# A change to a kernel

A Trainium2 kernel in raw Bass. Each change is traced through the code before it is run; then its result is given, and at the end why.

## The inputs

From the reference program:

~~~python
D_MODEL = 1024
BATCH = 1
SEQ = 512
DEPTH = 1
D_MIX = D_MODEL
D_REC = D_MIX // 2
D_ATT = D_MIX - D_REC
N_LRU_BLOCKS = 8
LRU_BLOCK = D_REC // N_LRU_BLOCKS
LRU_C = 8.0
CONV_WIDTH = 4
HEAD_DIM = 64
N_HEADS = D_ATT // HEAD_DIM
DILATED_PATTERNS = ((128, 1), (512, 4), (2048, 16))
ROPE_THETA = 10000.0
NORM_EPS = 1e-6
NEG_INF = -1e30
D_IN_PROJ = 2 * D_REC + 4 * D_ATT
SPLIT_IDX = (D_REC, 2 * D_REC, 2 * D_REC + D_ATT, 2 * D_REC + 2 * D_ATT, 2 * D_REC + 3 * D_ATT)
DEPTH_2 = 2
GRID_W = 64
CTX_LEN = 256
Q_BLOCK = 128
EPS = 1e-6
N_MOD = 6
A_HEADS = D_MODEL // 256
A_VDIM = 2 * HEAD_DIM
B_HEADS = D_MODEL // 128
B_KV_HEADS = B_HEADS // 4
B_GROUP = B_HEADS // B_KV_HEADS
A_Q = A_HEADS * 2 * HEAD_DIM
A_K = A_HEADS * 2 * HEAD_DIM
A_V = A_HEADS * A_VDIM
B_Q = B_HEADS * HEAD_DIM
B_K = B_KV_HEADS * HEAD_DIM
B_V = B_KV_HEADS * HEAD_DIM
EVEN_SPLITS = [A_Q, A_Q + A_K, A_Q + A_K + A_V, A_Q + A_K + A_V + B_Q, A_Q + A_K + A_V + B_Q + B_K]
MLA_NOPE = 64
def setup_inputs(seed=0):
    out = dict(first_inputs(seed))
    for name, value in second_inputs(seed + 1).items():
        if name != "x":
            out[name + "_2"] = value
    return out
def setup_inputs(seed=0):
    import zlib
    import numpy as np
    out = dict(_drawn_inputs(seed))
    spreads = {}
    factors = {'conv_b': 4.05,
     'b_rg_a': 8.0,
     'b_rg_x': 8.0,
     'b_ada_2': 4.578,
     'norm_mix_2': 3.808,
     'a_qk_norm_2': 6.244,
     'diff_lambda_2': 4.528,
     'a_subln_2': 2.972,
     'b_qk_norm_2': 8.0,
     'mla_q_norm_2': 8.0,
     'mla_kv_norm_2': 5.1,
     'mla_qk_norm_2': 8.0}
    for name, (base, spread) in spreads.items():
        noise = np.random.default_rng([zlib.crc32(name.encode()), seed]).standard_normal(out[name].shape)
        drawn = base * np.exp(spread * noise) if base else spread * noise
        out[name] = __import__('jax').numpy.asarray(drawn.astype(out[name].dtype))
    for name, factor in factors.items():
        out[name] = (out[name] * factor).astype(out[name].dtype)
    return out
~~~

## The kernel

This version passes the check below. Parts that the changes do not touch are left out, as marked.

~~~python
from contextlib import ExitStack
import numpy as np
import concourse.bass as bass
from concourse import mybir
ALU = mybir.AluOpType
ACT = mybir.ActivationFunctionType
F32 = mybir.dt.float32
FR = mybir.dt.float32r
I32 = mybir.dt.int32
U32 = mybir.dt.uint32
AX = mybir.AxisListType.X
D = 1024
# ... lines 13 to 86 left out
    def wait_ge(self, name, *key):
        if name == "read":
            b, v = self.c.bank[key]
            name = f"read{b}"
        elif name == "full":
            name = f"full{self.c.bank[key][0]}"
            v = self.c.value(name, key)
        else:
            v = self.c.value(name, key)
        if self.seen.get(name, 0) < v:
            self.e.wait_ge(self.c.sem(name), v)
            self.seen[name] = v
# ... lines 99 to 111 left out
def program(nc, T, out, known):
    ctx = ExitStack()
    with ctx:
        C = Counts(nc, ctx, known)
        v, s, g, pe, sp = nc.vector, nc.scalar, nc.gpsimd, nc.tensor, nc.sync
        V, S, G, P, Q = (Engine("V", v, C), Engine("S", s, C), Engine("G", g, C), Engine("P", pe, C),
                         Engine("Q", sp, C))
        K = Banks(P, C)
        arena = nc.sbuf_tensor("AR", [128, 207 * 256], F32)
        AR = arena.__enter__()
        arena.__exit__(None, None, None)
        ctx.enter_context(nc.sbuf_tensor("gap0", [128, 15280], F32))
        RQ = ctx.enter_context(nc.sbuf_tensor("RQ", [128, 512], FR))
        ctx.enter_context(nc.sbuf_tensor("gap2", [128, 336], F32))
        RK = []
        for j in range(6):
            ctx.enter_context(nc.sbuf_tensor(f"gapk{j}", [128, 512], F32))
            RK.append(ctx.enter_context(nc.sbuf_tensor(f"RK{j}", [128, 512], FR)))
# ... lines 130 to 144 left out
        GB = [AR[:, (24 + 4 * i) * 256:(28 + 4 * i) * 256] for i in range(4)] + [AR[:, 103 * 256:107 * 256]]
        MS = Region(40, 4)
        RB0, RB1 = (AR[:, (44 + 4 * i) * 256:(48 + 4 * i) * 256] for i in range(2))
        M = Region(52, 11)
        XN0, H0, F0 = 63 * 256, 87 * 256, 111 * 256
# ... lines 150 to 153 left out
        HT6 = AR[:, H0:H0 + 24 * 256].rearrange("p (c t) -> p c t", c=8)
        HT4 = AR[:, H0:H0 + 16 * 256].rearrange("p (c t) -> p c t", c=8)
# ... lines 156 to 168 left out
        rows, rowsc = AR[0:NROWS - 24, H0:H0 + 128], AR[0:24, H0 + 256:H0 + 384]
        WAX = AR[:, H0 + 4096:H0 + 5120].rearrange("p (a c n) -> p a c n", a=2, c=4)
        pos_i = AR[0:4, H0 + 5120:H0 + 5248].bitcast(I32)
        pos_f = AR[0:4, H0 + 5248:H0 + 5376]
        dlam = AR[:, H0 + 5376:H0 + 5632]
        COL = M.take(NROWS)
        brows = AR[0:48, H0 + 128:H0 + 256]
        prows = AR[0:6, F0 + 8192:F0 + 9216]
        sl = AR[:, H0 + 5632:H0 + 5888].rearrange("p (k m) -> p k m", m=32)
# ... lines 178 to 197 left out
        def add(key, src, shape, slot):
            LOAD_AT[key] = (slot, len(users[slot]), shape)
            users[slot].append(key)
            LOADS.append((key, src))
        def cyc(key, src, shape, slots):
            n = rr[tuple(slots)] = rr.get(tuple(slots), -1) + 1
# ... lines 204 to 210 stand in the diff
                for h in hs:
# ... lines 212 to 219 stand in the diff
                if (nm, l) == ("down", 0):
                    src = src.rearrange("(s p c) n -> p s (c n)", s=2, c=2)
                else:
                    src = src.rearrange("(p c) n -> p (c n)", c=4)
                cyc((nm, l, e, h), src, (4, 1024), ten if l else eight)
        def expert_loads(l):
            expert_load("gate", l, 0)
            for e in range(16):
                expert_load("up", l, e)
                if e < 15:
                    expert_load("gate", l, e + 1)
                expert_load("down", l, e)
        ada_loads(-1, [0, 1], two + [2, 3])
        for i in range(6):
            colchunk(("win", i), T["w_in"][0], i * 512, i * 512 + 512, two)
        ada_loads(-1, [2], two)
        ada_loads(0, [0, 1, 2], two)
        colchunk(("wout", 0), T["w_out"][0], 0, 512, [2])
# ... lines 238 to 249 stand in the diff
        ada_loads(1, [3], [6, 2], (0,))
        for i in range(2):
            colchunk(("outo", i), T["w_out_odd_2"][0], i * 512, i * 512 + 512, two)
        ada_loads(1, [3], [6, 2], (1,))
        ada_loads(1, [4], [3, 7])
        expert_loads(1)
        def weight(key):
            slot, _, (k, n) = LOAD_AT[key]
            return SLOT[slot][:, 0:k * n].rearrange("p (c n) -> p c n", c=k)
        def weight_wait(e, key):
            e.wait_ge(f"w{LOAD_AT[key][0]}", key)
        def slot_freed(e, slot, key):
            kind = key[0]
            if kind == "ada":
                e.wait_ge("full", "ada", key[1], key[2], key[3])
# ... lines 265 to 270 left out
            elif kind == "oute":
                e.wait_ge("full", "oute", key[1], 5)
# ... lines 273 to 304 left out
        ADA_NO = {a: i for i, a in enumerate(ADA)}
        BIAS_ROW = [a for a in ADA if a[1] in (2, 5)]
        BIAS_COL = [a for a in ADA if a[1] in (0, 1)]
        BIAS_PERM = [a for a in ADA if a[1] in (3, 4)]
        def ada_groups(l, j):
            if l < 0:
# ... lines 311 to 324 stand in the diff
            if (l, j) == (1, 5):
                Q.wait_ge("rb0", 1)
            if n:
                Q.wait_ge("read", "ada", *BIAS_ROW[n - 1], 1)
# ... lines 329 to 334 left out
        def pe_ada_mm(l, j, h, b, k0=0, k1=8):
            if k0 == 0:
                K.fill(b, "ada", l, j, h)
                weight_wait(P, ("ada", l, j, h))
                P.wait_ge("silu", "c" if l < 0 else "c2")
            w = weight(("ada", l, j, h))
            for k in range(k0, k1):
                c0 = 32 * (k % 4)
                m = pe.matmul(bank(b)[c0:c0 + 32, :], (sl if l < 0 else sl2)[:, k, :], w[:, k, :], start=(k < 4),
                              stop=(k >= 4), tile_position=(0, c0))
            if k1 == 8:
                m.then_inc(*K.full("ada", l, j, h))
        def pe_ada_end(l, j, b, b2=None):
            P.wait_ge("d2", "x")
            P.wait_ge("read", "ada", l, j, 0)
            P.wait_ge("read", "ada", l, j, 1)
            if j in (2, 5):
                for n, (gi, si, np_) in enumerate(ada_groups(l, j)):
                    for h in range(2):
                        b_ = K.fill(b2 if b2 and h else b, "adab", l, j, gi, h)
                        pe.matmul(bank(b_)[0:np_, :], sel[:, 128 * si:128 * si + np_], row_mem(l, j)[:, 512 * h:512 * h + 512],
                                  start=True, stop=True).then_inc(*K.full("adab", l, j, gi, h))
            else:
                for hf, b_ in enumerate((b, b2)):
                    K.fill(b_, "adat", l, j, hf)
                    for k in range(4 * hf, 4 * hf + 4):
                        m = pe.transpose(bank(b_)[:, 128 * (k % 4):128 * (k % 4) + 128],
                                         row_mem(l, j)[:, perm(k) if j > 2 else slice(128 * k, 128 * k + 128)], ident)
# ... lines 363 to 369 stand in the diff
            V.wait_ge("full", "ada", l, j, h)
            src, dst = bank(V.bank_of(("ada", l, j, h))), row_mem(l, j)[:, 512 * h:512 * h + 512]
            if j in (2, 5):
                V.wait_ge("bias", l, j)
                v.tensor_tensor(dst, RB0[:, 512 * h:512 * h + 512], src, ALU.add).then_inc(*V.read("ada", l, j, h))
            else:
                v.tensor_copy(dst, src).then_inc(*V.read("ada", l, j, h))
        def dve_ada_end(l, j):
            Mm = 1 if l < 0 else 2
            if j in (2, 5):
                for gi, si, np_ in ada_groups(l, j):
                    for h in range(2):
                        dst = GB[gi][0:np_, 512 * h:512 * h + 512]
                        V.wait_ge("full", "adab", l, j, gi, h)
                        src = bank(V.bank_of(("adab", l, j, gi, h)))[0:np_, :]
                        if l < 0:
                            V.wait_ge("d2", "x")
                            v.tensor_tensor(dst, src, dst, ALU.mult).then_inc(*V.read("adab", l, j, gi, h))
                        else:
                            v.tensor_copy(dst, src).then_inc(*V.read("adab", l, j, gi, h))
                return
            if (l, j) in ((0, 0), (0, 1)):
                V.wait_ge("read", "hT", "n1", 7, 0)
            if (l, j) in ((1, 0), (1, 1)):
                V.wait_ge("read", "hT", "ne", 7, 0)
                V.wait_ge("read", "hT", "nc", 7, 0)
            if (l, j) in ((1, 3), (1, 4)):
                V.wait_ge("x0T", 15)
            V.wait_ge("read", "bcol")
            V.wait_ge("read", "pcol")
            bcol_ = PCOL[:, :, BIAS_PERM.index((l, j))] if j > 2 else BCOL[:, BIAS_COL.index((l, j)), :]
            for hf in range(2):
                V.wait_ge("full", "adat", l, j, hf)
                v.tensor_reduce(MC[j][:, 4 * hf:4 * hf + 4, 0:Mm],
                                bank(V.bank_of(("adat", l, j, hf))).rearrange("p (k g m) -> p k m g", k=4, g=4)[:, :, 0:Mm, :],
                                AX, ALU.add).then_inc(*V.read("adat", l, j, hf))
            for hf in range(2):
                V.wait_ge("read", "adat", l, j, hf)
            v.tensor_tensor(MC[j][:, :, 0:Mm], MC[j][:, :, 0:Mm], bcol_.unsqueeze(2).broadcast_to([128, 8, Mm]), ALU.add)\
                .then_inc(*V.up("mcol", l, j))
            if j in (1, 4):
                gcol = PCOL[:, :, 4 + l] if j == 4 else col("norm_pre", 0, 8) if l < 0 else col("norm_mix_2", 8 * l, 8)
                V.wait_ge("mcol", l, j)
                for m_ in range(Mm):
                    v.scalar_tensor_tensor(MG[j][:, :, m_], MC[j][:, :, m_], 1.0, gcol, ALU.add, ALU.mult)\
                        .then_inc(*V.up("mod", l, j, m_))
        def pe_ada(l, j, b):
            pe_ada_mm(l, j, 0, b)
            pe_ada_mm(l, j, 1, 13 - b)
            pe_ada_end(l, j, b, 13 - b)
        def dve_ada(l, j):
            dve_ada_row(l, j, 0)
            dve_ada_row(l, j, 1)
            dve_ada_end(l, j)
        NORM = {"n1": (X, XN6, 4, 0, -1, (0, 1)), "nc": (CX, XN6[:, 4:6, :], 2, 4, 0, (0, 1)),
                "ne": (X, XN6, 4, 0, 0, (0, 1)), "m0": (XALL, XN6, 6, 0, 0, (3, 4)),
                "no": (XALL, XN6, 6, 0, 1, (0, 1)), "m1": (XALL, XN6, 4, 0, 1, (3, 4))}
        HTP = {"n1": [(0, 4, 0)], "nc": [(4, 2, 1)], "ne": [(0, 4, 0)], "m0": [(0, 4, 0), (4, 2, 1)],
# ... lines 428 to 431 left out
        def act_norm(tag):
            src, xn, nt = NORM[tag][0:3]
            for j in range(nt):
                junk = xn[:, j, :]
                if tag in ("m0", "m1"):
                    junk = AR[:, H0 + 5120:H0 + 6144]
                    S.wait_ge("res", MLAST[NORM[tag][4]], OUTP[MLAST[NORM[tag][4]]] + j)
                    if j:
                        S.wait_ge("sq", tag, j - 1)
                if tag == "no":
                    S.wait_ge(f"xr{j}", 0)
                if tag == "n1":
                    S.wait_ge(f"dx{j}", 0)
                s.activation(junk, src[:, j, :], ACT.Square, accum_out=SSQ[tag][:, j:j + 1])\
# ... lines 446 to 453 stand in the diff
        def dve_norm(tag, behind_first=None):
            src, xn, nt = NORM[tag][0:3]
            V.wait_ge("sq", tag, nt - 1)
            dve_rstd_a(tag, SSQ[tag], 1.0 / D)
            dve_rstd_b(tag)
            V.wait_ge("rs", tag)
            for j in range(0, nt, 2):
                v.tensor_scalar(xn[:, j, :], src[:, j, :], RS[tag][1][:, j:j + 1], None, ALU.mult)\
                    .then_inc(*V.up("xn_v", tag, j))
                if j == 0 and behind_first:
                    behind_first()
# ... lines 465 to 475 left out
        def pe_hT(tag, behind=None, chunks=(0, 8)):
            n = chunks[0] * len(HTP[tag])
            xn_wait(P, tag)
            for c in range(*chunks):
                for pi, (j0, nj, m_) in enumerate(HTP[tag]):
                    b = K.fill(((4, 5, 2, 3) if tag in ("m0", "m1") else (4, 5, 6, 7))[n % 4], "hT", tag, c, pi)
                    n += 1
                    for j in range(nj):
                        m = pe.transpose(bank(b)[:, 128 * j:128 * j + 128],
                                         XN6[:, j0 + j, perm(c) if tag in ("m0", "m1") else
# ... lines 486 to 495 left out
        def dve_hT(tag):
# ... lines 497 to 499 left out
            for c in range(8):
                for pi, (j0, nj, m_) in enumerate(HTP[tag]):
# ... lines 502 to 507 left out
        def act_hT(tag):
# ... lines 509 to 511 left out
            for c in range(8):
                for pi, (j0, nj, m_) in enumerate(HTP[tag]):
# ... lines 514 to 521 left out
        class Attn:
            def __init__(self, tag, units, Pb, Pt, masked=False, fill=(), fills=None, Rb=None):
                self.tag, self.units, self.Pb, self.Pt, self.masked = tag, units, Pb, Pt, masked
                self.Rb = Rb
                self.mx, self.den, self.rd = st(16), st(8), st(8)
                self.mixed = bool(units[-1].get("mix"))
                n = len(units)
                rest, self.fill = list(fill), []
                for i in range(n):
                    k = -(-len(rest) // (n - i))
                    self.fill.append(rest[:k])
                    rest = rest[k:]
                if fills is not None:
                    self.fill = [fills.get(i, []) for i in range(n)]
                for i, u in enumerate(units):
                    r_ = u.get("row")
                    if r_ is not None:
                        uses = qp_use[r_]
                        u["cell"] = QP[r_][len(uses) % 2]
                        n_ = 256 * r_ + 128 * (len(uses) % 2)
                        u["cellr"] = RQ[:, n_:n_ + 128]
                        u["cell_before"] = uses[-2] if len(uses) >= 2 else None
                        uses.append((tag, i))
        def pool_attn(A):
            for i, u in enumerate(A.units):
# ... lines 547 to 552 left out
        def pe_scores(A, i):
# ... lines 554 to 563 left out
            if u.get("khl"):
                at = 0
                for n0, n1, *parts in u["khl"]:
                    for n_, kk_ in enumerate(parts):
# ... lines 568 to 589 left out
        def pe_attn(A, fill=None):
            n = len(A.units)
            for step in range(n + 4):
                if step < n:
                    pe_scores(A, step)
                i = step - 2
                if 0 <= i < n and not A.units[i].get("skip"):
                    pe_turn_p(A, i)
                i = step - 3
                if 0 <= i < n and not A.units[i].get("skip"):
                    u = A.units[i]
                    nn = u["nk"] // 128
                    b = K.fill(6 + (i // 2 if A.mixed else i) % 2, "pv", A.tag, i)
                    P.wait_ge("read", "tr", A.tag, i)
                    u["vready"](P)
                    ptc = A.Pt[i % len(A.Pt)]
                    for k in range(nn):
                        m = pe.matmul(bank(b)[:, 0:128], ptc[:, 128 * k:128 * k + 128], u["v"](k), start=(k == 0),
                                      stop=(k == nn - 1))
                    m.then_inc(*K.full("pv", A.tag, i))
                i = step - 4
                if 0 <= i < n:
                    for it in A.fill[i]:
                        fill(it)
        def act_exp(A, i):
# ... lines 615 to 622 left out
            if i >= 8:
                S.wait_ge("rd", A.tag, i - 8 + (i % 2 == 0 and A.Rb is not None))
# ... lines 625 to 628 left out
        def act_attn(A, fill=None):
            n = len(A.units)
            for step in range(n + 4):
                i = step - 1
                if A.mixed and 0 <= i < n and A.units[i].get("mix"):
                    pc = A.Pb[i % len(A.Pb)]
                    S.wait_ge("mixr", A.tag, i)
                    S.wait_ge("read", "sc", A.tag, i)
                    s.activation(pc[:, 0:A.units[i]["nk"]], pc[:, 0:A.units[i]["nk"]], ACT.Copy,
                                 scale=A.rd[:, i % 8:i % 8 + 1]).then_inc(*S.up("mixs", A.tag, i))
                if step < n:
                    act_exp(A, step)
                i = step - 2
                if 0 <= i < n and i % 2 == 0 and not A.units[i].get("skip"):
                    nk = A.units[i]["nk"]
                    if i >= len(A.Pt):
                        S.wait_ge("full", "pv", A.tag, i - len(A.Pt))
                    S.wait_ge("full", "tr", A.tag, i)
                    s.copy(A.Pt[i % len(A.Pt)][:, 0:nk], psf[:, 2048:2048 + nk]).then_inc(*S.read("tr", A.tag, i))
                i = step - 4
                if 0 <= i < n:
                    for it in A.fill[i]:
                        fill(it)
        def dve_max(A, i):
            u = A.units[i]
            nk, p0 = u["nk"], 2 * (i % 2)
            nm = A.mx[:, i % 8:i % 8 + 1]
# ... lines 656 to 659 left out
            if A.masked:
# ... lines 661 to 666 left out
                v.tensor_scalar(nm, nm, -1.0, None, ALU.mult).then_inc(*V.up("mx", A.tag, i))
            else:
                v.tensor_reduce(nm, sc_, AX, ALU.max, negate=True).then_inc(*V.up("mx", A.tag, i))
# ... lines 670 to 677 left out
        def dve_attn(A, fill=None):
            n = len(A.units)
            for step in range(n + 4):
# ... lines 681 to 695 left out
                if 0 <= i < n and i % 2 and not A.units[i].get("skip"):
                    nk = A.units[i]["nk"]
                    k = i - (len(A.Pt) if not A.mixed else 2 * len(A.Pt))
                    if not A.mixed and i >= len(A.Pt):
                        V.wait_ge("full", "pv", A.tag, i - len(A.Pt))
                    if A.mixed and i >= 2:
                        V.wait_ge("full", "pv", A.tag, i - 2)
# ... lines 703 to 706 left out
                if 0 <= i < n and not A.units[i].get("skip"):
                    u = A.units[i]
                    b, vo, dv = V.bank_of(("pv", A.tag, i)), u.get("vo", 0), u["dv"]
                    V.wait_ge("full", "pv", A.tag, i)
                    if A.mixed:
                        v.tensor_copy(u["out"], bank(b)[:, vo:vo + dv]).then_inc(*V.read("pv", A.tag, i))
                    else:
                        V.wait_ge("rd", A.tag, i)
                        v.tensor_scalar(u["out"], bank(b)[:, vo:vo + dv], A.rd[:, i % 8:i % 8 + 1], None, ALU.mult)\
                            .then_inc(*V.read("pv", A.tag, i))
# ... lines 717 to 720 left out
        def pool_pairs(A, fill=None):
# ... lines 722 to 750 left out
        def pe_pairs(A, fill=None):
            n = len(A.units)
            for step in range(n + 4):
# ... lines 754 to 765 left out
                if i % 2 and 0 <= i < n:
# ... lines 767 to 777 left out
                    m.then_inc(*K.full("pv", A.tag, i))
        def pt_free(e, A, i):
            k = i - len(A.Pt)
            if k >= 0:
                e.wait_ge("read" if k % 2 else "full", "pv", A.tag, k + 1 - k % 2)
        def act_pairs(A, fill=None):
# ... lines 784 to 797 left out
        def dve_pairs(A, fill=None):
            n = len(A.units)
            for step in range(n + 4):
# ... lines 801 to 822 left out
                if i % 2 and 0 <= i < n:
# ... lines 824 to 826 left out
                    V.wait_ge("full", "pv", A.tag, i)
                    v.tensor_tensor(A.units[i]["out"], bank(b)[:, 0:128], A.Pt[i % len(A.Pt)][:, nk:nk + 128], ALU.mult)\
                        .then_inc(*V.read("pv", A.tag, i))
        OUTP = {"oute": 6, "outo": 4}
        def ot_parts(key):
            return [(c, j0, nj) for c in range(4) for (j0, nj) in ((0, 4), (4, 2))] if key == "oute" else []
        def pe_outproj(key, O, OT):
            nts = OUTP[key]
            for k, (c, j0, nj) in enumerate(ot_parts(key)):
# ... lines 836 to 838 left out
                m.then_inc(*K.full("ot", key, k))
            n = 0
            k = len(ot_parts(key))
            if k:
                P.wait_ge("read", "ot", key, k - 1)
                P.wait_ge("read", "ot", key, k - 2)
# ... lines 845 to 854 left out
        def act_outproj(key, OT, scale_blk):
            for k, (c, j0, nj) in enumerate(ot_parts(key)):
                if k % 2 == 0:
                    S.wait_ge("full", "ot", key, k)
                    src = bank(S.bank_of(("ot", key, k)))[:, 0:128 * nj]
                    dst = OT[:, c, 128 * j0:128 * (j0 + nj)]
                    if scale_blk is not None and c < 4:
                        s.activation(dst, src, ACT.Copy, scale=scale_blk).then_inc(*S.read("ot", key, k))
                    else:
                        s.copy(dst, src).then_inc(*S.read("ot", key, k))
        def dve_outproj(key, OT, scale_blk, tmps, l):
            nts = OUTP[key]
            for k, (c, j0, nj) in enumerate(ot_parts(key)):
                if k % 2:
                    V.wait_ge("full", "ot", key, k)
                    src = bank(V.bank_of(("ot", key, k)))[:, 0:128 * nj]
                    dst = OT[:, c, 128 * j0:128 * (j0 + nj)]
                    if scale_blk is not None and c < 4:
                        v.tensor_scalar(dst, src, scale_blk, None, ALU.mult).then_inc(*V.read("ot", key, k))
                    else:
                        v.tensor_copy(dst, src).then_inc(*V.read("ot", key, k))
# ... lines 876 to 918 left out
        def sp_loads_late():
            sp.dma_start(mask, T["k_mask"]).then_inc(*Q.up("d1", "x", by=16))
            Q.wait_ge("wax0", 0)
            for a, nm in enumerate(("w_rg_a", "w_rg_x")):
                for b in range(2):
                    sp.dma_start(WAX[64 * b:64 * b + 64, a, :, 64 * b:64 * b + 64],
                                 T[nm][0].rearrange("(c b) i j -> b i c j", b=2)[b]).then_inc(*Q.up("d1", "x", by=16))
# ... lines 926 to 936 left out
        def sp_loads():
# ... lines 938 to 947 left out
            sp.dma_start(GB[0], T["norm_post"][0].partition_broadcast(128)).then_inc(*Q.up("d2", "x", by=16))
# ... lines 949 to 1065 left out
        def act_win_cols(n, dst):
            S.wait_ge("full", "ada", -1, 1, 1)
# ... lines 1068 to 1120 left out
        def act_lru(c, stage):
# ... lines 1122 to 1129 left out
            if stage == 1:
                S.wait_ge("gate", c, 0)
# ... lines 1132 to 1145 left out
        def dve_lru(c, stage):
            if stage == 0:
                for a, dst in enumerate((A2, A3)):
                    V.wait_ge("read", "lru", c, a)
                    v.tensor_scalar(dst, dst, 0.5, 0.5, ALU.mult, ALU.add).then_inc(*V.up("gate", c, a))
            if stage == 1:
                V.wait_ge("gate", c, 1)
# ... lines 1153 to 1252 left out
        def pool_wr(l):
            if l == 0:
                G.wait_ge("full", "sc", "eb", 46)
# ... lines 1256 to 1273 left out
        units = []
# ... lines 1275 to 1281 left out
        def fine(l, j):
            return [("ada", l, j, h, k) for h in range(2) for k in (0, 2, 4, 6)] + [("none",), ("ada_end", l, j)]
        fills = [("lru", i) for i in range(5)] + fine(-1, 2) + [("silu_gb", j) for j in range(4)]
# ... lines 1285 to 1291 left out
        def pe_fill1(it):
            if it == ("lru", 0):
                pe_lru(3)
            if it[0] == "ada":
                _, l, j, h, k = it
                pe_ada_mm(l, j, h, (1, 3)[h], k, k + 2)
            if it[0] == "ada_end":
                pe_ada_end(it[1], it[2], 1, 3)
            if it[0] == "ya_sq":
                K.fill(3, "yasq")
                P.wait_ge("ones", 0)
                P.wait_ge("yasq", 3)
                for j in range(4):
                    for c in range(4):
                        m = pe.matmul(bank(3)[:, 2 * j:2 * j + 2], xa[:, c, 128 * j:128 * j + 128], ones,
                                      start=(c == 0), stop=(c == 3))
                m.then_inc(*K.full("yasq"))
# ... lines 1309 to 1320 left out
        def dve_fill1(it):
            if it[0] == "lru":
                dve_lru(3, it[1])
            if it[0] == "ada" and it[4] == 6:
                dve_ada_row(it[1], it[2], it[3])
            if it[0] == "ada_end":
                dve_ada_end(it[1], it[2])
            if it[0] == "silu_gb":
                j = it[1]
                V.wait_ge("sgb_t", j)
                v.scalar_tensor_tensor(gb[:, j, :], YT[j % 2], 1.0, gb[:, j, :], ALU.add, ALU.mult)\
                    .then_inc(*V.up("sgb", j))
            if it[0] == "ya_sq":
                V.wait_ge("full", "yasq")
                v.tensor_copy(ssa, bank(3)[:, 0:8].rearrange("p (j a) -> p j a", a=2)[:, :, 0])\
                    .then_inc(*V.read("yasq"))
                V.wait_ge("read", "yasq")
                dve_rstd_a("ya", ssa, 1.0 / 512)
                dve_rstd_b("ya")
        mixb = AR[:, F0 + 6144:F0 + 10240].rearrange("p (j d) -> p j d", j=4)
        def dve_yb():
            V.wait_ge("sgb", 3)
            for i in (30, 31):
                V.wait_ge("read", "pv", "a1", i)
# ... lines 1345 to 1474 left out
        for ij in [(i, j) for i in (0, 1) for j in range(4)] + [(i, j) for i in (2, 3, 4) for j in range(6)]:
# ... lines 1476 to 1478 left out
            if ij[0] != 2:
                EVEN.append(("hn", *ij))
                behind.append(ij)
# ... lines 1482 to 1484 left out
        for k, (i, j) in enumerate(HNS):
# ... lines 1486 to 1589 left out
        Pb4 = [AR[:, H0 + 768 * i:H0 + 768 * i + 768] for i in range(4)]
        PTb = [AR[:, H0 + 3072 + 768 * i:H0 + 3840 + 768 * i] for i in range(2)]
        RbA = [AR[:, H0 + 4096 + 128 * i:H0 + 4224 + 128 * i] for i in range(2)]
        OT = AR[:, F0:F0 + 6144].rearrange("p (c t) -> p c t", c=8)
        units = []
        for j in range(6):
            k0, nk = (0, 768) if j < 4 else (512, 256)
            for h in range(4):
                for c in range(2):
                    units.append(dict(q=QK[64 * c:64 * c + 64, h, 128 * j:128 * j + 128], k=QK[:, 4 + h, k0:k0 + nk],
# ... lines 1600 to 1604 left out
        def khl(kv, p, r):
            return [(n0, n1, a[64 * r:64 * r + 64, :], QK[64 * r:64 * r + 64, 12 if kv == r else 13, n0:n1])
                    for (n0, a), n1 in zip(KHL[kv][p], (512, 768))]
        def act_khl(i):
            kv, r = i // 2, i % 2
            S.wait_ge("read", "hturn", *HTS[-1])
            S.wait_ge("read", "hturn", *HTS[-2])
            for n, (n0, n1, a, src) in enumerate(khl(kv, 0, r)):
                s.copy(a, src).then_inc(*S.up("kh", kv, r, n))
        def dve_khl(i):
            kv, r = i // 2, i % 2
# ... lines 1616 to 1622 stand in the diff
            for h in range(8):
                r = h % 2
                def kready(e):
                    QK_ready(e)
                    e.wait_ge("kl", 1, 1, 1)
                hl = [(0, 512, *(KHL[h // 4][p][0][1] for p in range(2))),
                      (0, 256, *(KHL[h // 4][p][1][1] for p in range(2)))]
                units.append(dict(q=QK[64 * r:64 * r + 64, 8 + h // 2, 128 * j:128 * j + 128],
# ... lines 1631 to 1643 stand in the diff
                S.wait_ge("read", "pv", "ea", 45)
                S.wait_ge("read", "pv", "ea", 47)
                if j:
                    S.wait_ge("sub", j - 1)
                s.activation(sq, O6[:, j, 0:512], ACT.Square).then_inc(*S.up("subsq", j))
            if it[0] == "rstd":
                act_rstd("sub")
        def dve_fillB(it):
            if it[0] == "sq":
                j = it[1]
                V.wait_ge("subsq", j)
                v.tensor_reduce(ssA[:, 4 * j:4 * j + 4], sq.rearrange("p (h f) -> p h f", f=128), AX, ALU.add)\
                    .then_inc(*V.up("sub", j))
            if it[0] == "rstd":
# ... lines 1658 to 1663 stand in the diff
                V.wait_ge("rs", "sub")
                v.tensor_tensor(o3, o3, RS["sub"][1][:, 4 * j:4 * j + 4].unsqueeze(2).broadcast_to([128, 4, 128]),
                                ALU.mult).then_inc(*V.up("subo", j))
        def dve_gsc():
            v.tensor_scalar(gsc, col("a_subln_2"), 1.0 - LAM0, None, ALU.mult).then_inc(*V.up("gsc", 0))
        tmps = [AR[:, H0 + 512 * i:H0 + 512 * i + 512] for i in range(2)]
        def pe_oute():
            P.wait_ge("subo", 5)
            P.wait_ge("read", "pv", "eb", 47)
            pe_outproj("oute", O6, OT)
        norm_mem("m0")
        MLAST = {0: "oute", 1: "outo"}
        XDRAM = {0: T["x_rows"], 1: out.rearrange("a t d -> (a t) d")}
        lt, tk = AR[:, H0 + 768:H0 + 1536], AR[0:48, H0:H0 + 512]
        vals, idxu = AR[0:48, H0 + 512:H0 + 576], AR[0:48, H0 + 576:H0 + 640].bitcast(U32)
        idxf = AR[0:48, H0 + 640:H0 + 704]
# ... lines 1680 to 1686 left out
        def pe_route(l):
            parts = HTP[f"m{l}"]
            def route(half):
                P.wait_ge("wr", l)
                hT_wait(P, f"m{l}", 4 * half + 3)
                for pi, (n0, n1) in enumerate(((0, 512), (512, 768))[0:len(parts)]):
# ... lines 1693 to 1795 left out
        def moe_order():
            o = [("turn_x", 0, 0), ("gate", 0, 0), ("gate", 0, 1), ("turn_x", 1, 0)]
# ... lines 1798 to 1879 left out
        def act_experts0():
            for kind, e, h in moe_order():
# ... lines 1882 to 1888 left out
                if kind == "turn_a":
                    if e >= 2:
                        S.wait_ge("used", ("down", 0, e - 2, 1))
# ... lines 1892 to 1897 left out
        def dve_experts0():
            yo = moe_mem(0)[1]
            mod_wait(V, "m0")
# ... lines 1901 to 1904 left out
            for kind, e, h in moe_order():
# ... lines 1906 to 1938 left out
                if kind == "down" and h == 1:
# ... lines 1940 to 1942 left out
                    for q_ in range(2):
                        p_ = slice(64 * q_, 64 * q_ + 64)
                        t = v.scalar_tensor_tensor(yo[e % 2][0:64, 512 * q_:512 * q_ + 512], bank(4)[p_, :], GT[p_, e:e + 1],
                                                   GB[3][p_, 512 * q_:512 * q_ + 512], ALU.mult, ALU.mult)
                    t.then_inc(*V.read("down0", e))
                    for q_ in range(4):
                        p_, n_ = slice(32 * q_, 32 * q_ + 32), slice(256 * q_, 256 * q_ + 256)
                        t = v.scalar_tensor_tensor(yo[e % 2][64:96, n_], bank(5)[p_, 0:256], GTC[p_, e:e + 1],
                                                   GB[4][p_, n_], ALU.mult, ALU.mult)
                    t.then_inc(*V.read("downc", e))
        xF1 = [RB0[:, 512 * i:512 * i + 512].rearrange("p (k c) -> p k c", c=64) for i in range(2)]
        aF1 = [RB1[:, 512 * i:512 * i + 512].rearrange("p (k c) -> p k c", c=128) for i in range(2)]
        ac1 = [mask, QPX]
        def pe_experts1():
            xs, _ = moe_mem(1)
            nb_ = 0
            for kind, e, h in moe_order():
# ... lines 1960 to 1973 left out
                else:
                    b = {"gate": 0, "up": 2, "down": 4}[kind] + e % 2
                    if h == 0:
                        K.fill(b, kind + "1", e)
                    if kind == "down":
# ... lines 1979 to 1981 left out
                    last = (kind, e, h) == ("down", 15, 1)
# ... lines 1983 to 1987 left out
                    for c in range(4):
                        if last and c == 2:
                            weight_wait(P, (kind, 1, e, h))
                        op = aF1[e % 2][:, c, 64 * h:64 * h + 64] if kind == "down" else xF1[e % 2][:, 4 * h + c, :]
# ... lines 1992 to 1996 left out
        def act_experts1():
            for kind, e, h in moe_order():
                if kind == "gate" and h == 1:
# ... lines 2000 to 2004 left out
                if kind == "turn_a":
                    if e >= 2:
                        S.wait_ge("used", ("down", 1, e - 2, 1))
# ... lines 2008 to 2010 left out
        def dve_experts1():
# ... lines 2012 to 2015 left out
            for kind, e, h in moe_order():
# ... lines 2017 to 2025 left out
                if kind == "gate" and h == 1:
# ... lines 2027 to 2034 left out
                if kind == "down" and h == 1:
# ... lines 2036 to 2039 left out
                    for q_ in range(2):
                        p_ = slice(64 * q_, 64 * q_ + 64)
                        t = v.scalar_tensor_tensor(yo[e % 2][:, 512 * q_:512 * q_ + 512], bank(b)[p_, :], GT[p_, e:e + 1],
                                                   GB[3][p_, 512 * q_:512 * q_ + 512], ALU.mult, ALU.mult)
# ... lines 2044 to 2073 left out
        def act_moe(l):
# ... lines 2075 to 2078 left out
            act_norm(tag)
            act_hT(tag)
            act_aff(l)
            s.preload_act_table_set("exp_and_others")
# ... lines 2083 to 2113 stand in the diff
        def sp_moe(l):
            nts = dims(l)[0]
            xn_wait(Q, f"m{l}")
            sp.dma_start(T["h_rows"][0:128 * nts, :].rearrange("(j p) d -> p j d", p=128), XN6[:, 0:nts, :])\
# ... lines 2118 to 2123 left out
        cqT = AR[:, F0:F0 + 1024].rearrange("p (c t) -> p c t", c=2)
        ckT = AR[:, F0 + 1024:F0 + 1792]
        krn = AR[:, F0 + 1792:F0 + 1984].rearrange("p (j f) -> p j f", j=6)
        TM = AR[:, F0 + 1984:F0 + 2496].rearrange("p (s j c f) -> p s j c f", s=2, j=4, c=2)
        GRP = []
        for i in range(2):
            o_ = F0 + 2496 + 6656 * i
            GRP.append((AR[0:96, o_:o_ + 2048].rearrange("p (h t) -> p h t", h=4),
# ... lines 2132 to 2143 left out
        def dve_tables_odd():
# ... lines 2145 to 2148 left out
            V.wait_ge("full", "ada", 1, 1, 0)
# ... lines 2150 to 2158 left out
        def pe_odd():
# ... lines 2160 to 2162 left out
            pe_ada_mm(1, 2, 0, 7)
            pe_ada_mm(1, 2, 1, 6)
            for j in range(6):
# ... lines 2166 to 2171 left out
                if j == 1:
                    pe_ada_end(1, 2, 7)
# ... lines 2174 to 2179 left out
            for i, (j0, nj) in enumerate(((0, 4), (4, 2))):
# ... lines 2181 to 2203 left out
        def dve_odd():
# ... lines 2205 to 2215 left out
            dve_ada_row(1, 2, 0)
            dve_ada_row(1, 2, 1)
            taken(0)
            taken(1)
            dve_ada_end(1, 2)
# ... lines 2221 to 2240 left out
            for i, (j0, nj) in enumerate(((0, 4), (4, 2))):
# ... lines 2242 to 2244 left out
            for i, (j0, j1) in enumerate(((0, 4), (4, 6))):
# ... lines 2246 to 2279 left out
        def grp_free(e, gi):
            if gi >= 2:
                e.wait_ge("full", "pv", "o", 16 * (gi - 2) + 15)
# ... lines 2283 to 2420 left out
        units, fills = [], {}
        for gi in range(4):
# ... lines 2423 to 2427 left out
            for hp in range(2):
                for j in range(4):
                    for hh in (2 * hp, 2 * hp + 1):
                        units.append(dict(q=qTg[:, hh, 128 * j:128 * j + 128], k=kTg[:, hh, :], nk=768, ready=ready,
                                          vready=vready, v=lambda k, hh=hh, Vg=Vg: Vg[:, k, 64 * hh:64 * hh + 64],
                                          out=OT4[:, 2 * gi + hp, 128 * j:128 * j + 128]))
            if gi < 3:
                for i in range(STEPS[gi + 1]):
                    fills.setdefault(max(0, 16 * gi - 2 + i), []).append(("up", gi + 1, i))
        ATO = Attn("o", units, Pb4, [RB0, RB1, GB[3]], fills=fills, Rb=RbA)
        norm_mem("m1")
        def tensor():
            pe_colc()
            pe_ada_mm(-1, 0, 0, 0)
            pe_bcols()
            pe_ada_mm(-1, 0, 1, 1)
            pe_ada_end(-1, 0, 6, 7)
            pe_ada_mm(-1, 1, 0, 2)
            pe_cols()
            pe_hT("n1", chunks=(0, 4))
            pe_ada_mm(-1, 1, 1, 3)
            pe_ada_end(-1, 1, 0, 1)
# ... lines 2450 to 2454 left out
            pe_attn(AT1, pe_fill1)
            pe_mixa(0)
            pe_mixa(1)
            pe_ybT()
# ... lines 2459 to 2465 stand in the diff
            pe_ada(1, 0, 7)
            pe_ada(1, 1, 6)
            pe_hT("no")
# ... lines 2469 to 2472 left out
            P.wait_ge("read", "pv", "o", 63)
            pe_outproj("outo", None, OT4)
            pe_moe(1)
        def vector():
# ... lines 2477 to 2479 left out
            dve_norm("n1")
            dve_ada_row(-1, 1, 0)
            dve_cols()
            dve_ada_row(-1, 1, 1)
            dve_ada_end(-1, 1)
# ... lines 2485 to 2494 left out
            dve_attn(AT1, dve_fill1)
            dve_yb()
            dve_norm("nc")
            dve_wout()
            dve_hT("nc")
            dve_x1()
            dve_norm("ne")
            dve_tables()
# ... lines 2503 to 2509 stand in the diff
            V.wait_ge("gsc", 0)
            dve_outproj("oute", OT, gsc, tmps, 0)
            dve_moe(0)
            dve_ada(1, 0)
            dve_ada(1, 1)
            dve_norm("no")
# ... lines 2516 to 2523 left out
        def scalar():
# ... lines 2525 to 2536 left out
            act_attn(AT1, act_fill1)
# ... lines 2538 to 2543 left out
            s.preload_act_table_set("natural_log_exp_and_others")
            act_grid()
            S.wait_ge("x1", 3)
# ... lines 2547 to 2553 stand in the diff
            act_outproj("oute", OT, gsc)
            act_moe(0)
            s.preload_act_table_set("natural_log_exp_and_others")
# ... lines 2557 to 2565 left out
        def gpsimd():
# ... lines 2567 to 2571 left out
            pool_attn(ATA)
            pool_pairs(ATB, lambda it: None)
            pool_outproj("oute", tmps)
# ... lines 2575 to 2579 left out
            G.wait_ge("read", "pv", "o", 63)
# ... lines 2581 to 2584 left out
        def sync():
            for i, (key, src) in enumerate(LOADS):
                slot, no, (k, n) = LOAD_AT[key]
# ... lines 2588 to 2590 left out
                    sp_loads()
                if i == 3:
                    sp_loads_rows()
                if i == 6:
# ... lines 2595 to 2601 stand in the diff
                if key == ("ada", 1, 2, 0):
                    Q.wait_ge("scat", 0, 15)
# ... lines 2604 to 2614 stand in the diff
                if slot == 6 and key[1] == 0:
                    Q.wait_ge("xw", 0)
                if key == ("ada", 1, 3, 0):
                    xn_wait(Q, "no")
                if key == ("ada", 1, 3, 1):
                    Q.wait_ge("full", "pv", "o", 47)
                    Q.wait_ge("upk", 3, 5)
                    Q.wait_ge("upU", 3, 9)
                if key == ("ada", 1, 4, 1):
                    Q.wait_ge("full", "pv", "o", 63)
                if slot == 11 and not no:
                    Q.wait_ge("full", "route", 1, 0)
                if slot == 9 and key[1] == 0:
                    Q.wait_ge("xw", 0)
                if key == ("down", 1, 0, 0):
                    Q.wait_ge("xw", 1)
                if slot == 10 and not no:
                    idx_wait(Q, 1)
                if no:
                    slot_freed(Q, slot, users[slot][no - 1])
                dst = SLOT[slot][:, 0:k * n]
                if key == ("down", 1, 15, 1):
                    sp.dma_start(dst[:, 0:2048], src[:, 0:2048]).then_inc(*Q.up("wlast", 0, by=16))
                    dst, src = dst[:, 2048:4096], src[:, 2048:4096]
                sp.dma_start(dst if len(src.shape) == 2 else dst.rearrange("p (c n) -> p c n", c=k), src).then_inc(*Q.up(f"w{slot}", key, by=16))
# ... lines 2640 to 2672 left out
~~~

## The check

Each version is built for the chip and then run in the instruction-level simulator with its race detector on. The run must end, and the outputs must be finite and agree with the reference within bounds. A version can fail by a data race, a semaphore race, a deadlock, NaN or inf, wrong values, a read of memory that it has not written, or a refusal by the build. The simulator fills memory that was never written with NaN and refuses most reads of bytes that still belong to an earlier tile. The race detector takes semaphore waits and drains, with what follows from them, as order. Queue order serves between TensorE's matmuls and transposes, except in the row-tile case below; on another engine it does not order a compute instruction's write after an earlier compute instruction's read, whatever the distance. It also counts as data races, when nothing orders them, two engines on one PSUM bank and 32-partition quadrant, reads included; two matmuls from different row tiles of one tiling mode into one bank and quadrant; and two Pool instructions in which different Q7 cores both read or both write the same 16 partitions, the cores being counted from each operand's start partition. A wait on an engine's compute instruction covers its earlier compute instructions. Most reads of SBUF or PSUM bytes last written under another tensor's name are refused, padding included.

## Change 1, to the kernel above

~~~diff
--- before.py
+++ after.py
@@ -204,7 +204,7 @@
             add(key, src, shape, slots[n % len(slots)])
         def colchunk(key, w, n0, n1, slots):
             cyc(key, w[:, n0:n1].rearrange("(c p) n -> p c n", p=128), (w.shape[0] // 128, n1 - n0), slots)
-        two, eight, ten = [0, 1], [0, 1, 2, 3, 6, 9, 4, 5], [4, 5, 0, 1, 3, 11, 9, 6, 2, 10]
+        two, eight, ten = [0, 1], [4, 5, 0, 1, 2, 3, 6, 9], [4, 5, 0, 1, 3, 11, 9, 6, 2, 10]
         def ada_loads(l, js, slots, hs=(0, 1)):
             w = T["w_ada"][0] if l < 0 else T["w_ada_2"][l]
             for j in js:
@@ -212,8 +212,6 @@
                     colchunk(("ada", l, j, h), w, j * 1024 + h * 512, j * 1024 + h * 512 + 512, slots)
         def expert_load(nm, l, e):
             for h in range(2):
-                if (nm, l, e, h) == ("up", 0, 0, 1):
-                    ada_loads(0, [5], [4, 5])
                 if (nm, l, e, h) == ("gate", 1, 1, 0):
                     ada_loads(1, [5], [6, 2])
                 src = T[f"w_exp_{nm}_2"][l, e, h * 512:h * 512 + 512, :]
@@ -238,12 +236,11 @@
         colchunk(("wout", 1), T["w_out"][0], 512, 1024, two)
         for i, (a, b) in enumerate(EVEN_CH):
             colchunk(("even", i), T["w_in_even_2"][0], a, b, two)
+        ada_loads(0, [3, 4, 5], two)
         for i in range(2):
             colchunk(("oute", i), T["w_out_even_2"][0], i * 512, i * 512 + 512, two)
-        ada_loads(0, [3], [8, 7])
-        ada_loads(0, [4], [4, 5])
         expert_loads(0)
-        ada_loads(1, [0, 1, 2], [0, 1, 2, 3, 4, 5])
+        ada_loads(1, [0, 1, 2], [4, 5, 0, 1, 2, 3])
         colchunk(("odd",), T["w_in_odd_2"][0], 0, 416, two)
         add(("kvup",), T["w_kv_up_2"][0], (1, 2048), 0)
         add(("qup",), T["w_q_up_2"][0].rearrange("(c p) n -> p c n", p=128), (2, 1536), 1)
@@ -311,14 +308,16 @@
                 return [(0, 0, 128)]
             if j == 2:
                 return [(1, 0, 128), (2, 1, 128)] if l == 0 else [(2, 0, 128)]
-            return [(3, 0, 128), (4, 1, 128)] if l == 0 else [(3, 0, 128)]
+            return [(4, 1, 128), (3, 0, 128)] if l == 0 else [(3, 0, 128)]
         def ada_row_used(e, l, j):
             if j in (2, 5):
                 e.wait_ge("full", "adab", l, j, ada_groups(l, j)[-1][0], 1)
             else:
                 e.wait_ge("full", "adat", l, j, 1)
         def row_mem(l, j):
-            return AR[:, H0:H0 + 1024] if j == 4 else RB1
+            if (l, j) == (0, 5):
+                return GB[3]
+            return AR[:, H0:H0 + 1024] if (l, j) == (1, 4) else RB1
         def sp_bias(l, j):
             n = BIAS_ROW.index((l, j))
             Mm = 1 if l < 0 else 2
@@ -363,7 +362,7 @@
                     m.then_inc(*K.full("adat", l, j, hf))
         def dve_ada_row(l, j, h):
             n = ADA_NO[(l, j)]
-            if j == 4:
+            if (l, j) == (1, 4):
                 res_wait(V, MLAST[l])
             elif n:
                 ada_row_used(V, *ADA[n - 1])
@@ -446,8 +445,6 @@
                     .then_inc(*S.up("sq", tag, j))
             act_rstd(tag)
             S.wait_ge("rs", tag)
-            if tag == "m0":
-                S.wait_ge("full", "ada", 0, 3, 0)
             for j in range(1, nt, 2):
                 s.activation(xn[:, j, :], src[:, j, :], ACT.Copy, scale=RS[tag][1][:, j:j + 1])\
                     .then_inc(*S.up("xn_a", tag, j))
@@ -1616,7 +1613,21 @@
             for n, ((n0, n1, a, src), hi) in enumerate(zip(khl(kv, 1, r), khl(kv, 0, r))):
                 V.wait_ge("kh", kv, r, n)
                 v.tensor_tensor(a, src, hi[2].bitcast(F32), ALU.subtract).then_inc(*V.up("kl", kv, r, n))
-        ATA = Attn("ea", units, Pb4, PTb, fills={8 + 8 * i: [i] for i in range(4)})
+        fills = {8 + 8 * i: [("khl", i)] for i in range(4)}
+        for i, it in enumerate(fine(0, 3) + fine(0, 4)):
+            fills.setdefault(30 + i * 9 // 10, []).append(it)
+        ATA = Attn("ea", units, Pb4, PTb, fills=fills)
+        def pe_fillA(it):
+            if it[0] in ("ada", "ada_end"):
+                pe_fill1(it)
+        def act_fillA(it):
+            if it[0] == "khl":
+                act_khl(it[1])
+        def dve_fillA(it):
+            if it[0] == "khl":
+                dve_khl(it[1])
+            else:
+                dve_fill1(it)
         units = []
         for j in range(6):
             k0, nk = (0, 768) if j < 4 else (512, 256)
@@ -1631,13 +1642,16 @@
                                   khl=hl if j < 4 else hl[1:], row=r, nk=nk, ready=kready, vready=VV_ready,
                                   v=lambda k, h=h, k0=k0: VV[:, k0 // 128 + k, 512 + 64 * (h // 4):576 + 64 * (h // 4)],
                                   out=OT[:, 4 + h // 2, 128 * j:128 * j + 128]))
-        ATB = Attn("eb", units, Pb4, [AR[:, H0 + 3072:H0 + 4096], GB[0], GB[3]], Rb=RbA,
-                   fill=[("sq", j) for j in range(6)] + [("rstd",)] + [("mul", j) for j in range(6)])
+        fillsB = [("sq", j) for j in range(6)] + [("rstd",)] + [("mul", j) for j in range(6)]
+        fillsB += [("ada", 0, 5, h, k) for h in range(2) for k in (0, 2, 4, 6)]
+        ATB = Attn("eb", units, Pb4, [AR[:, H0 + 3072:H0 + 4096], GB[0], AR[:, F0 + 14592:F0 + 15616]],
+                   Rb=RbA, fills={i: [it] for i, it in enumerate(fillsB)})
         ssA, gsc = st(24), st(1)
         rstd_mem("sub", 24)
         sq = AR[:, H0 + 4608:H0 + 5120]
         def pe_fillB(it):
-            pass
+            if it[0] == "ada":
+                pe_ada_mm(0, 5, it[3], 7, it[4], it[4] + 2)
         def act_fillB(it):
             if it[0] == "sq":
                 j = it[1]
@@ -1658,6 +1672,8 @@
                 V.wait_ge("sub", 5)
                 dve_rstd_a("sub", ssA, 1.0 / 128)
                 dve_rstd_b("sub")
+            if it[0] == "ada" and it[4] == 6:
+                dve_ada_row(0, 5, it[3])
             if it[0] == "mul":
                 j = it[1]
                 o3 = O6[:, j, 0:512].rearrange("p (h f) -> p h f", f=128)
@@ -2083,31 +2099,37 @@
             act_experts1() if l else act_experts0()
         def dve_moe(l):
             tag = f"m{l}"
-            for h in range(2):
-                dve_ada_row(l, 3, h)
             def fourth():
                 for h in range(2):
                     dve_ada_row(l, 4, h)
-            dve_norm(tag, fourth)
-            dve_ada_end(l, 3)
-            dve_ada_end(l, 4)
+            if l:
+                for h in range(2):
+                    dve_ada_row(l, 3, h)
+                dve_norm(tag, fourth)
+                dve_ada_end(l, 3)
+                dve_ada_end(l, 4)
+            else:
+                dve_norm(tag)
             dve_hT(tag)
             dve_topk(l)
             dve_idx(l)
-            dve_ada_row(l, 5, 0)
-            dve_ada_row(l, 5, 1)
+            if l:
+                dve_ada_row(l, 5, 0)
+                dve_ada_row(l, 5, 1)
             dve_ada_end(l, 5)
             dve_experts1() if l else dve_experts0()
         def pe_moe(l):
-            for j, b0 in ((3, 6), (4, 4)):
-                for h in range(2):
-                    pe_ada_mm(l, j, h, b0 + h)
-            pe_ada_end(l, 3, 6, 7)
-            pe_ada_end(l, 4, 0, 1)
+            if l:
+                for j, b0 in ((3, 6), (4, 4)):
+                    for h in range(2):
+                        pe_ada_mm(l, j, h, b0 + h)
+                pe_ada_end(l, 3, 6, 7)
+                pe_ada_end(l, 4, 0, 1)
             pe_route(l)
             pe_topk(l)
-            for h in range(2):
-                pe_ada_mm(l, 5, h, 4 + h)
+            if l:
+                for h in range(2):
+                    pe_ada_mm(l, 5, h, 4 + h)
             pe_idx(l)
             pe_ada_end(l, 5, 4, 5)
             pe_experts1() if l else pe_experts0()
@@ -2459,7 +2481,7 @@
             pe_wout()
             pe_hT("nc")
             pe_even()
-            pe_attn(ATA, lambda i: None)
+            pe_attn(ATA, pe_fillA)
             pe_pairs(ATB, pe_fillB)
             pe_oute()
             pe_moe(0)
@@ -2503,7 +2525,7 @@
             dve_even()
             V.wait_ge("full", "even", 4, 5)
             V.wait_ge("full", "hturn", *HTS[-1])
-            dve_attn(ATA, dve_khl)
+            dve_attn(ATA, dve_fillA)
             V.wait_ge("full", "pv", "ea", 47)
             dve_pairs(ATB, dve_fillB)
             dve_gsc()
@@ -2547,7 +2569,7 @@
             act_norm("ne")
             act_even()
             S.wait_ge("full", "even", 4, 5)
-            act_attn(ATA, act_khl)
+            act_attn(ATA, act_fillA)
             S.wait_ge("full", "pv", "ea", 47)
             act_pairs(ATB, act_fillB)
             S.wait_ge("gsc", 0)
@@ -2595,7 +2617,7 @@
                     sp_loads_late()
                 if key[0] == "ada" and key[3] == 1 and key[2] in (2, 5):
                     sp_bias(key[1], key[2])
-                if key == ("up", 0, 0, 1):
+                if key == ("down", 0, 0, 0):
                     sp_moe(0)
                 if key == ("gate", 1, 1, 1):
                     sp_moe(1)
@@ -2604,11 +2626,9 @@
                     for j in range(6):
                         sp.dma_start(XALL[:, j, :], T["x_rows"][128 * j:128 * j + 128, :])\
                             .then_inc(*Q.up(f"xr{j}", 0, by=16))
-                if key[0:3] in (("ada", 0, 3), ("ada", 0, 4)):
+                if key[0:3] == ("gate", 0, 0):
                     Q.wait_ge("full", "pv", "eb", 47)
-                if slot == 8:
-                    Q.wait_ge("full", "ot", "oute", len(ot_parts("oute")) - 1)
-                if key[0:2] in (("gate", 0), ("up", 0)):
+                if key[0:3] == ("gate", 0, 1):
                     Q.wait_ge("full", "oute", 1, 5)
                 if key == ("wout", 0):
                     Q.wait_ge("full", "yasq")
~~~

### Trace

1. The diff, in order:
- `eight` is rotated to start at slots 4, 5.
- `ada_loads(0, [5], …)` leaves `expert_load`; ada (0,3), (0,4), (0,5) now load through `two` before `oute`.
- `ada_loads(1, [0, 1, 2], …)` changes its slot list from `[0, 1, 2, 3, 4, 5]` to `[4, 5, 0, 1, 2, 3]`.
- `ada_groups` for (0,5) gives group 4 first, then 3; `row_mem` for (0,5) becomes `GB[3]`, and for (0,4) `RB1`.
- The `res_wait` stays only for (1,4); `act_norm` loses its wait on `("full", "ada", 0, 3, 0)`.
- ATA gains ada (0,3)/(0,4) items on banks 1 and 3; ATB gains (0,5) on bank 7, and its third Pt moves to `AR[:, F0 + 14592:F0 + 15616]`.
- `dve_moe` and `pe_moe` drop ada work for l = 0; `sync` moves `sp_moe(0)` and the expert gates.

2. ATA fills. `30 + i * 9 // 10` for i = 0..19 gives 30, 30, 31, 32, …, 38 (`ada_end` of (0,3)), 39, 39, …, 47 (`ada_end` of (0,4)). Unit 30 runs its fill at step 34, after `pe_scores` of 32..34. Can bank 1 still hold 768-wide scores? Units 32..47 have j = 4, 5 and nk = 256, hence only banks 0 and 2. Writing units 32 and 33 there already needed the reads of 30 and 31. DVE reads the row at items 3 and 7 (units 32 and 36), before the end at 38, and the refill of bank 1 at 39 goes through `K.fill`. Index 32 keeps `("khl", 3)` in the same list. The order closes. How ATB's unit 0 claims bank 1 after the last `adat` is left out.

3. ATB fills. Items 13..20 are ada (0,5), four matmul pairs per half, in bank 7. Does a pair's pv use bank 7 in between? That line is left out, so the point stays open. Weights: slots 0 and 1 take (0,3), (0,4), (0,5), then `oute`, each behind `slot_freed`. (0,5,0) needs (0,4,0) full, which happens in ATA, and `oute` needs (0,5) full, which happens in ATB before `pe_oute`. No cycle.

4. `GB[3]` as row and destination. PE issues group 4 (both halves), then group 3. DVE writes `GB[3][:, 0:512]` only after `full adab 0 5 3 0`, and 512:1024 only after half 1. Group 4's matmuls are earlier on PE, so each overwritten half has been read. `ada_row_used` takes `[-1][0]` = 3, now the last. This holds.

5. Slot addresses from printed evidence. Key (1,3,1) lands in slot 2 through `[6, 2]` and waits for pv o 47, `upk` 3 and `upU` 3. Those waits cover the last readers of group buffer 0 and of the latent operands: `cqT` at F0, `ckT` at F0+1024, and the `GRP` buffer from F0+2496. So slot 2 appears to cover F0 to F0+4096, a full 4096 words.

6. Expert loads of layer 0. gate 0 takes 4, 5; up 0 takes 0, 1; gate 1 takes 2, 3; down 0 takes 6, 9. Slot 6 waits `xw`, and `sp_moe(0)` is issued just before it at `("down", 0, 0, 0)`. Slots 2 and 3 now load ahead of `sp_moe(0)`, but behind `full oute 1 5` from gate (0,0,1), which ends the reads of OT.
Does gate (0,0,0) in slot 4 come too early, now that slot 8's wait on `ot` is gone? The old (0,4,0) used slot 4 behind that wait, but the wait was written for slot 8 alone. Slot 4's bytes are unseen, and no printed line contradicts pv eb 47.
Unit 47 uses Pt index 47 % 3 = 2, and DVE reads its tail after `full pv eb 47`. If slot 5 covers that Pt, its load is behind `oute`, which waits for the read of pv eb 47.

7. `dve_moe(0)`. The removed `res_wait` ordered the old H0 row. `dve_norm` still waits `sq` of the last tile, which ACT raises after `res`; nothing writes a row into H0 now. The ACT wait on ada (0,3,0) protected an early slot no longer loaded. This closes.

8. The rotation for layer 1. Before: (1,0) in slots 0, 1; (1,1) in 2, 3; (1,2) in 4, 5. After: (1,0) in 4, 5; (1,1) in 0, 1; (1,2) in 2, 3. Who writes slot 2's bytes near that time? `TM = AR[:, F0 + 1984:F0 + 2496]` lies inside slot 2 and holds the odd tables. `dve_tables_odd` carries `V.wait_ge("full", "ada", 1, 1, 0)`. That was the matmul that finished with slot 2 under the old list; the same idiom stands in `act_win_cols`, which waits on (-1,1,1), slot 3's user. The diff does not touch this line.

9. What now orders the table writes against slot 2? ada (1,1,0) is in slot 0, and the wait says nothing about the new load of slot 2. The load of (1,2,0) into slot 2 is issued after `scat 0 15` and the six `xr` loads; PE reads it at `pe_ada_mm(1, 2, 0, 7)`, at the start of `pe_odd`. If DVE writes TM after (1,1) and before that read, the write meets the DMA's write or PE's weight read. If the load lands second, the tables are destroyed. The Trainium skill's DMA page says the ordering an author has is the completion semaphore, and DVE waits here on neither w2 nor `full ada 1 2 0`.

10. Could the call stand after `dve_ada_row(1, 2, 0)` in `dve_odd`, which waits that key? The call site and lines 2150 to 2158 are left out. The wait on (1,1,0) would have no use that late, but the call may also stand earlier, near `dve_norm("no")`. Later odd writes in `dve_odd` follow `dve_ada_row(1, 2, …)` and are covered as far as printed.

11. Layer 1's later loads into slots 4 and 5 follow (1,4,1), which waits pv o 63, so reordering those is harmless.

12. Weighing: the layer-0 move is closed wherever lines are printed, with bank 7 in ATB the main unseen point. The stale wait on ada (1,1,0) guards a slot that now receives ada (1,2,0), and nothing printed orders the TM writes with that load or its matmuls. The forecast is a data race in SBUF at the odd tables, with the unseen call site as the remaining doubt.

Verdict before the run: it fails with a data race (chance of passing: 27 in 100).

### Result

The version failed with a data race.

~~~text
RaceCondition: Single-core race (core 0)
WRITE(AR) without proper synchronization with prior op READ(AR) which is DVE instruction #1129, but this WRITE is only synchronized with DVE instructions through #1128. The current op is SDMA packets on HWDGE queue of SP (qSPDynamicHW) engines 0,1,2,3,4,5,6,7,8,9,10,11,12,13,14,15 (#76 on engine 0).
Prior Instruction I-11321 : DVE TensorTensor wait:S[s_full6]>=80 out=[dt.float32@AR_set+34432:[[52992, 128], [1, 128]]] in=[dt.float32@PS_set+3072:[[4096, 128], [1, 128]], dt.float32@AR_set+43264:[[52992, 128], [1, 128]]] op=AluOpType.mult  update:S[s_read6]++1
Current Instruction I-16832 :  SP DMACopy out=[dt.float32@AR_set+40704:[[52992, 128], [1, 4096]]] in=[dt.float32@in_w_exp_gate_2_dram_set+524288:[[4096, 128], [1, 4096]]] queue=qSPDynamicHW mode=Copy oob_is_err=True cce_op=AluOpType.bypass single_packet=False ant_dge_precooked=True  update:S[s_w5]+=16
~~~

## Trying a fix

Step 6 misses this. Keys are `(nm, l, e, h)`, so the new `("gate", 0, 1)` wait names expert 1; both halves of expert 0 wait only for `full pv eb 47`. The write starts at 40704 in slot 5, source offset 524288 = 512*1024: `("gate", 0, 0, 1)`. It runs to 44800. F0 = 28416, so the moved Pt starts at 43008; DVE's read at 43264 is its tail, `nk` = 256. The output 34432 = F0 + 7*768 + 640 is unit 47. DVE starts that multiply after the full the load waits for. Q must wait for its `read`, covering both slots without waiting for `oute`. The same kind of slip likely meets TM in slot 2 (steps 8, 9); a later DVE wait could deadlock, so (1,1) returns to slots 2, 3.

~~~diff
--- before.py
+++ after.py
@@ -241,5 +241,5 @@
             colchunk(("oute", i), T["w_out_even_2"][0], i * 512, i * 512 + 512, two)
         expert_loads(0)
-        ada_loads(1, [0, 1, 2], [4, 5, 0, 1, 2, 3])
+        ada_loads(1, [0, 1, 2], [0, 1, 2, 3, 4, 5])
         colchunk(("odd",), T["w_in_odd_2"][0], 0, 416, two)
         add(("kvup",), T["w_kv_up_2"][0], (1, 2048), 0)
@@ -2628,5 +2628,5 @@
                             .then_inc(*Q.up(f"xr{j}", 0, by=16))
                 if key[0:3] == ("gate", 0, 0):
-                    Q.wait_ge("full", "pv", "eb", 47)
+                    Q.wait_ge("read", "pv", "eb", 47)
                 if key[0:3] == ("gate", 0, 1):
                     Q.wait_ge("full", "oute", 1, 5)
~~~

The `read` increment comes from the very multiply in the message, and DVE itself waited for `full`, so PE's reads stay covered. `pe_oute` already uses that wait, so no cycle appears. The restored list brings back the slots of the passing kernel; `slot_freed` still guards layer 0's rotated last users, and all those are queued earlier. A second fault in the unprinted memory map of layer 0's experts remains the main risk. Chance of passing: 77 in 100.

The patched version passed the check.

The run confirms that SP's wait on the `read` of unit 47 orders the load behind the tail's reader; nothing was run on a chip. That hunk cures the fault and keeps the new loading order. The restored slot list gives up layer 1's rotation. Its need was guessed from left-out lines, as "likely" says, and no run tested it alone, so neither the TM fault nor the feared deadlock is proven.

## Why change 1 failed

The deciding rule, from the check, is that a wait covers the instruction whose increment it awaits and what is ordered before that one, but not an instruction that the same increment releases. Before the change the third Pt was `GB[3]`, and `key[0:2] in (("gate", 0), ("up", 0))` put the gate loads behind `oute`. The Trainium skill calls engines unsynchronized, so a chip could lose the Pt tail too; not run.

The trace in hindsight. The verdict named the outcome, a data race, but by a wrong cause: steps 8 to 10 blamed TM and slot 2, which the message does not name.

Step 6 stood at the place and closed it wrongly. "behind `full oute 1 5` from gate (0,0,1)" is false: the condition names layer 0, expert 1, so that line first applies at gate (0,1,0), which is queued after both halves of gate expert 0. Slots 2 and 3 do wait for `oute`. "its load is behind `oute`" is false for slot 5. Step 12's "the layer-0 move is closed wherever lines are printed" is false for the same reason: the printed condition leaves that load unordered with the Pt read.

Steps 8 to 10 rested on the unseen call of `dve_tables_odd`. No run tested that suspicion; in the patched version ada (1,1,0) uses slot 2 again, so the doubt is absent there.

To carry over. When a scratch buffer moves into bytes that a later load reuses, decode the load's key condition field by field, and require that it waits for the last reader's own increment or for something ordered after it; the `full` that releases that reader is not enough.
